# A change to a kernel

A Trainium2 kernel in Tile. Each change is traced through the code before it is run; then its result is given, and at the end why.

## The inputs

From the reference program:

~~~python
D_MODEL = 1024
BATCH = 1
SEQ = 512
DEPTH = 2
HEAD_DIM = 64
MIX_WIDTH = D_MODEL
ATT_Q_HEADS = (MIX_WIDTH // 2) // HEAD_DIM
ATT_KV_HEADS = 2
ATT_GROUP = ATT_Q_HEADS // ATT_KV_HEADS
ATT_WIDTH = ATT_Q_HEADS * HEAD_DIM
ATT_KV_WIDTH = ATT_KV_HEADS * HEAD_DIM
WINDOW = 128
BLOCK = 128
RWKV_HEADS = (MIX_WIDTH // 4) // HEAD_DIM
RWKV_WIDTH = RWKV_HEADS * HEAD_DIM
DECAY_LORA = 64
ICLR_LORA = 64
GATE_LORA = 128
RWKV_GN_EPS = 64e-5
CONV_WIDTH = MIX_WIDTH - ATT_WIDTH - RWKV_WIDTH
CONV_K = 3
ATT_PROJ_WIDTH = ATT_WIDTH + 2 * ATT_KV_WIDTH
RWKV_SIZES = (RWKV_WIDTH, RWKV_WIDTH, RWKV_WIDTH, DECAY_LORA, ICLR_LORA, GATE_LORA)
RWKV_PROJ_WIDTH = 3 * RWKV_WIDTH + DECAY_LORA + ICLR_LORA + GATE_LORA
CONV_PROJ_WIDTH = 3 * CONV_WIDTH
PROJ_WIDTH = ATT_PROJ_WIDTH + RWKV_PROJ_WIDTH + CONV_PROJ_WIDTH
D_FF = 2816
N_MOD = 9
EPS = 1e-6
kernel_name = "hymba_style_hybrid_swa_rwkv7_shortconv_macaron_adaln"
_drawn_inputs = setup_inputs
def setup_inputs(seed: int = 0) -> dict:
    key = jax.random.key(seed)
    ks = iter(jax.random.split(key, 32))
    nrm = lambda shape, s: jax.random.normal(next(ks), shape, jnp.float32) * s
    L, D = DEPTH, D_MODEL
    return {
        'x': nrm((BATCH, SEQ, D), 1.0),
        'c': nrm((BATCH, D), 1.0),
        'w_ada': nrm((L, D, N_MOD * D), 0.1 * D ** -0.5),
        'b_ada': nrm((L, N_MOD * D), 0.01),
        'g_ffn1': 1.0 + nrm((L, D), 0.05),
        'w_ffn1_in': nrm((L, D, 2 * D_FF), D ** -0.5),
        'w_ffn1_out': nrm((L, D_FF, D), D_FF ** -0.5),
        'g_mix': 1.0 + nrm((L, D), 0.05),
        'w_mix_in': nrm((L, D, PROJ_WIDTH), D ** -0.5),
        'w_mix_out': nrm((L, MIX_WIDTH, D), MIX_WIDTH ** -0.5),
        'att_q_gain': 1.0 + nrm((L, HEAD_DIM), 0.05),
        'att_k_gain': 1.0 + nrm((L, HEAD_DIM), 0.05),
        'att_sinks': nrm((L, ATT_Q_HEADS), 1.0),
        'rwkv_mu': jax.random.uniform(next(ks), (L, RWKV_PROJ_WIDTH), jnp.float32),
        'rwkv_w0': jax.random.uniform(next(ks), (L, RWKV_WIDTH), jnp.float32, -6.0, -1.0),
        'rwkv_w_w2': nrm((L, DECAY_LORA, RWKV_WIDTH), 0.1 * DECAY_LORA ** -0.5),
        'rwkv_a0': nrm((L, RWKV_WIDTH), 0.1),
        'rwkv_a_w2': nrm((L, ICLR_LORA, RWKV_WIDTH), 0.1 * ICLR_LORA ** -0.5),
        'rwkv_g_w2': nrm((L, GATE_LORA, RWKV_WIDTH), GATE_LORA ** -0.5),
        'rwkv_k_k': 1.0 + nrm((L, RWKV_WIDTH), 0.1),
        'rwkv_k_a': 1.0 + nrm((L, RWKV_WIDTH), 0.1),
        'rwkv_r_k': nrm((L, RWKV_HEADS, HEAD_DIM), 0.1),
        'rwkv_gn_w': 1.0 + nrm((L, RWKV_WIDTH), 0.05),
        'rwkv_gn_b': nrm((L, RWKV_WIDTH), 0.01),
        'conv_w': nrm((L, CONV_K, CONV_WIDTH), CONV_K ** -0.5),
        'g_ffn2': 1.0 + nrm((L, D), 0.05),
        'w_ffn2_in': nrm((L, D, 2 * D_FF), D ** -0.5),
        'w_ffn2_out': nrm((L, D_FF, D), D_FF ** -0.5),
    }
def setup_inputs(seed=0):
    import zlib
    import numpy as np
    out = dict(_drawn_inputs(seed))
    spreads = {}
    factors = {'att_q_gain': 6.777,
     'att_k_gain': 7.327,
     'att_sinks': 12.419,
     'rwkv_w_w2': 8.0,
     'rwkv_a0': 3.526,
     'rwkv_a_w2': 3.645,
     'rwkv_gn_w': 3.338,
     'rwkv_gn_b': 8.0}
    for name, (base, spread) in spreads.items():
        noise = np.random.default_rng([zlib.crc32(name.encode()), seed]).standard_normal(out[name].shape)
        drawn = base * np.exp(spread * noise) if base else spread * noise
        out[name] = __import__('jax').numpy.asarray(drawn.astype(out[name].dtype))
    for name, factor in factors.items():
        out[name] = (out[name] * factor).astype(out[name].dtype)
    return out
~~~

## The kernel

This version passes the check below. Parts that the changes do not touch are left out, as marked.

~~~python
import math
from contextlib import nullcontext
import concourse.bass as bass
import concourse.tile as tile
from concourse import mybir
from concourse._compat import with_exitstack
F32 = mybir.dt.float32
F32R = mybir.dt.float32r
I32 = mybir.dt.int32
AF = mybir.ActivationFunctionType
ALU = mybir.AluOpType
AXL = mybir.AxisListType
ORDER = mybir.DependencyInfo(mybir.DependencyClass.NoSync, mybir.DependencyReason.DATA)
SYNC = mybir.DependencyInfo(mybir.DependencyClass.Sync, mybir.DependencyReason.DATA)
P = 128
D = 1024
T = 512
L = 2
KD = D // P
FF = 2816
NF = FF // P
EPS = 1e-6
GN_EPS = 64e-5
NB = T // P
CH = 64
NC = T // CH
HB = math.exp(-0.5) / 2
BASE = 16
PAD = 24
GROUPS = ((0, 12), (12, 22))
STEP = 0.65
PACE = {"rwkv": 1.1, "att": 1.0, "LT": 1.0}
LOG = False
def _columns(spec):
    cols, n = {}, 0
    for name, w in spec:
        cols[name] = (n, n + w)
        n += w
    return cols, n
PAR, NPAR = _columns((
# ... lines 41 to 44 left out
CON, NCON = _columns((
# ... lines 46 to 49 left out
def trunk_kernel(ctx, tc, ins, out, layers=L, phases=("ffn1", "mix", "ffn2")):
    nc = tc.nc
    PSUM = bass.MemoryType.PSUM
    const = ctx.enter_context(tc.tile_pool(name="const", bufs=1))
    small_ = ctx.enter_context(tc.tile_pool(name="small", bufs=2))
    hp_ = ctx.enter_context(tc.tile_pool(name="hres", bufs=1))
    wp = ctx.enter_context(tc.tile_pool(name="wp", bufs=3))
    hnp = [ctx.enter_context(tc.tile_pool(name=n, bufs=KD)) for n in ("hnp", "hnp2")]
    sp = ctx.enter_context(tc.tile_pool(name="sp", bufs=2))
    ps = ctx.enter_context(tc.tile_pool(name="ps", bufs=4, space=PSUM))
    dram = ctx.enter_context(tc.tile_pool(name="dram", bufs=1, space=bass.MemoryType.DRAM))
    tt, stt, ts = nc.vector.tensor_tensor, nc.vector.scalar_tensor_tensor, nc.vector.tensor_scalar
    act, mm = nc.scalar.activation, nc.tensor.matmul
    def E(name="e", dt=F32):
        return sp.tile([P, T], dt, name=name, tag="e", bufs=4)
    BANKS = ("mm", "r0", "r1", "x")
    turn = [0]
    def psum(shape, name, tag="x"):
        return ps.tile(shape, F32, name=name, tag=tag, bufs=2)
    def psmm(tags=("mm",)):
        turn[0] += 1
        return psum([P, T], "ps_mm", tags[turn[0] % len(tags)])
    def weave(x):
        return x.rearrange("p (b a) -> p a b", b=2)
    def paired(acc):
        return acc.rearrange("p (a b) -> p a b", b=2)
    def inorder(x, parts=1):
        return x.rearrange("p (h b a) -> p h b a", h=parts, b=2) if parts > 1 else x.rearrange("p (b a) -> p b a", b=2)
    class Woven:
        def __init__(self, pt, parts=1):
            self.parts = parts
            how = ("p (h a b) -> p h b a", {"h": parts}) if parts > 1 else ("p (a b) -> p b a", {})
            self.view = pt.rearrange(how[0], b=2, **how[1])
        def like(self, x):
            return inorder(x, self.parts)
        def pieces(self, x):
            return [(self.view, self.like(x))] if self.parts == 1 else [(self.view[:, h], self.like(x)[:, h]) for h in range(self.parts)]
    def mm3(acc, w, k, x, sl, start, stop):
        wH, wL, xH, xL = w[0][:, k], w[1][:, k], weave(x[0][:, sl]), weave(x[1][:, sl])
        acc = paired(acc)
        mm(acc, wH, xH, start=start, stop=False)
        mm(acc, wH, xL, start=False, stop=False)
        latest["large"] = mm(acc, wL, xH, start=False, stop=stop)
    latest = {}
    def queue_behind(name):
        return tc.issue_after(latest[name].ins) if name in latest else nullcontext()
    def split(hi, lo, src, behind=None):
        a, d = behind or (None, None)
        with queue_behind(a):
            nc.scalar.copy(hi, src)
        with queue_behind(d):
            return nc.vector.tensor_sub(lo, src, hi.bitcast(F32))
    ALL = slice(0, T)
    HALVES = (slice(0, T // 2), slice(T // 2, T))
    rows = (slice(0, CH), slice(CH, P))
    cT = const.tile([P, KD], F32, name="cT")
    nc.sync.dma_start(cT, ins["cT"])
    con = const.tile([P, NCON], F32, name="con")
    nc.sync.dma_start(con[:, :P], ins["con"][:, :P])
    h = []
    for i in range(KD):
        t = hp_.tile([P, T], F32, name=f"h{i}")
        nc.sync.dma_start(t, ins["xT"][i])
        h.append(t)
    par = const.tile([P, L, NPAR], F32, name="par")
    nc.sync.dma_start(par, ins["par"])
    const.tile([P, PAD], F32, name="pad")
    cact = const.tile([P, KD], F32, name="cact")
    act(cact, cT, AF.Silu)
    ones_f = sp.tile([P, P], F32, name="ones_f", tag="e", bufs=4)
    nc.vector.memset(ones_f, 1.0)
    ones_r = const.tile([P, P], F32R, name="ones_r")
# ... lines 122 to 125 left out
    for name, v in (("eps", EPS), ("eps64", 64 * EPS), ("gneps", GN_EPS), ("nhb", -HB)):
        t = const.tile([P, 1], F32, name=f"v_{name}")
        nc.vector.memset(t, v)
        vals[name] = t
    def prm(l, name):
        a, b = PAR[name]
        return par[:, l, a:b]
    def cst(name):
        a, b = CON[name]
        return con[:, a:b]
    def rep(name, n):
        a = cst(name)
        return a.unsqueeze(1).to_broadcast([P, n, a.shape[1]])
    def rep2(name, n):
        a = cst(name)
        return a.unsqueeze(1).unsqueeze(1).to_broadcast([P, 2, n, a.shape[1]])
    mod = {}
    ada_turn = [0]
    todo = [(l, i, k) for l in range(layers) for i in range(9) for k in range(KD)][2 * KD :]
    def ada_dot(out_, w, crep):
        stt(w, w, 1.0, crep, ALU.mult, ALU.mult, accum_out=out_)
    def ada_crep(pool):
        c = pool.tile([P, D], F32, name="crep", tag="crep", bufs=1)
        nc.sync.dma_start(c, ins["crep"])
        act(c, c, AF.Silu)
        return c
    def ada_steps(pool, crep, n, behind=None):
        cols = []
        for l, i, k in todo[:n]:
            ada_turn[0] += 1
            w = pool.tile([P, D], F32, name="wada", tag=("first", "third", "sum1")[ada_turn[0] % 3], bufs=1)
            nc.gpsimd.dma_start(w, ins["wadaT"][l, i, k])
            cols.append(w)
        with tc.issue_after(behind.ins) if behind else nullcontext():
            for m, (w, (l, i, k)) in enumerate(zip(cols, todo)):
                if (l, i) not in mod:
                    mod[l, i] = const.tile([P, KD], F32, name=f"mod{l}_{i}")
                ada_dot(mod[l, i][:, k : k + 1], w, crep)
                k0 = k if m == 0 or k == 0 else k0
                if k == KD - 1 or m == len(todo[:n]) - 1:
                    v = mod[l, i][:, k0 : k + 1]
                    tt(v, v, prm(l, "b_ada")[:, i * KD + k0 : i * KD + k + 1], ALU.add)
        del todo[:n]
    def ada_until(pool, crep, l, i):
        while todo and todo[0] <= (l, i, KD - 1):
            ada_steps(pool, crep, 1)
    def new_ss():
        return sp.tile([P, T], F32, name="ss", tag="ss")
    def add_ss(ss, i, sl=ALL):
        if ss is None:
            return
        if i == 0:
            act(ss[:, sl], h[0][:, sl], AF.Square)
        else:
            sq = square(i, sl)
            latest["dve"] = tt(ss[:, sl], ss[:, sl], sq, ALU.add)
    def square(i, sl):
        sq = E("sq")[:, sl]
        latest["act"] = act(sq, h[i][:, sl], AF.Square)
        return sq
    def norm(l, g, ish, isc, ss):
        hn = [tuple(hnp[k // 4].tile([P, T], F32R, name=n, tag="hn") for n in ("hnH", "hnL")) for k in range(KD)]
        gm = small_.tile([P, KD], F32, name="gmod", tag="gmod")
        rstd = {}
        def scale(ks=slice(0, KD)):
            stt(gm[:, ks], mod[l, isc][:, ks], 1.0, prm(l, g)[:, ks], ALU.add, ALU.mult)
        def stats(sl, sqs):
            pt = psum([P, 2], "ps_ss")
            for b in range(2):
                cols = slice(b * P, (b + 1) * P)
                parts = [ss[:, sl][:, cols]] + [sq[:, cols] for sq in sqs]
                for n, x in enumerate(parts):
                    mm(pt[:, b : b + 1], x, ones[:, :1], start=n == 0, stop=n == len(parts) - 1)
            r = E("rstd")[:, :2]
            latest["act"] = act(r, pt, AF.Sqrt, bias=vals["eps"], scale=1.0 / D)
            latest["dve"] = nc.vector.reciprocal(r, r)
            rstd[sl.start] = r
        def spread(sl):
            r, pt = rstd[sl.start], psum([P, T // 2], "ps_rstd", "r0" if sl.start else "x")
            for b in range(2):
                mm(pt[:, b * P : (b + 1) * P], r[:, b : b + 1].to_broadcast([P, P]), cst("ident"), start=True, stop=True, is_transpose=True)
            rstd[sl.start] = pt
        def apply(sl, ks=range(KD)):
            for i in ks:
                a, b, sh = hn[i][0][:, sl], hn[i][1][:, sl], mod[l, ish][:, i : i + 1]
                t = E("hn_t")[:, : T // 2]
                stt(t, h[i][:, sl], gm[:, i : i + 1], rstd[sl.start], ALU.mult, ALU.mult)
                latest["act"] = latest["norm_act"] = act(a, t, AF.Identity, bias=sh)
                latest["dve"] = latest["norm_dve"] = stt(b, t, sh, a.bitcast(F32), ALU.add, ALU.subtract)
        return hn, scale, stats, spread, apply
    loads = []
    def load_w(src, n=KD, raw=None, pair=None, behind=None):
        w = raw or wp.tile([P, KD, P], F32, name="wraw", tag="wraw", bufs=2)
        wH, wL = pair or (wp.tile([P, KD, P], F32R, name=x, tag=x, bufs=4) for x in ("wH", "wL"))
        loads.append(nc.sync.dma_start(w[:, :n], src))
        split(wH[:, :n], wL[:, :n], w[:, :n], behind)
        return wH, wL
    def projector(srcs, hn, tags, pts=None, ahead=0, ready=(), first=("mm", "mm", "r1")):
        ws = list(ready)
        def fetch(n):
            places = {3: ("norm_act", "norm_dve"), 4: ("act", "dve")} if ready else {}
            ws.extend(load_w(s, behind=places.get(len(ws))) for s in srcs[len(ws) : n])
# ... lines 228 to 242 left out
        for n in range(n0, len(srcs)):
# ... lines 244 to 249 left out
            yield Woven(pt)
    def residual(pt, i, gate, ss, sl=ALL):
        hs = inorder(h[i][:, sl])
        done = stt(hs, Woven(pt).view, gate[:, i : i + 1], hs, ALU.mult, ALU.add)
        add_ss(ss, i, sl)
        return done
    def last_residual(pt, i, gate, ss, sl):
        residual(pt, i, gate, None, sl)
        return None if ss is None else square(i, sl)
    def ffn(l, w_in, w_pair, w_out, hn, im, ss, need, then, first, ready, coming):
        H2 = T // 2
        lo_, hi_ = HALVES
        with tc.tile_pool(name="act", bufs=1) as ap_:
            com = {n: tuple(ap_.tile([P, 4, H2], F32R, name=x, tag="com", bufs=8) for x in ("comH", "comL")) for n in ("P1", "P2", "T3", "T4")}
            n_first = 2 if first is None else 4
            tiles = (t for t in projector([w_in[l, j, g] for j in range(2 * n_first) for g in range(2)], hn, BANKS[:3], first, 1, ready) if t is not None)
            xs, waiting, done, after, second = {}, [], [None], [None], [None]
            def flush():
                for f in waiting:
                    done[0] = f()
                waiting.clear()
            def hl(w, add_to=None):
                pair = tuple(wp.tile([P, KD, P], F32R, name=x, tag=x, bufs=4) for x in ("wH", "wL"))
                parted = split(*pair, w)
                if add_to is not None:
                    with tc.issue_after(parted.ins):
                        tt(add_to, add_to, w, ALU.add)
                return pair
            def raw(src, tag=None):
                w = (ap_.tile if tag else wp.tile)([P, KD, P], F32, name=tag or "wraw", tag=tag or "wraw", bufs=1 if tag else 2)
                with tc.issue_after(after[0].ins) if after[0] else nullcontext():
                    nc.sync.dma_start(w, src)
                return w
            def plus(w, src):
                nc.gpsimd.dma_start(w, src, accum_op=ALU.add)
            def new_x(p):
                X = tuple(ap_.tile([P, 2, T], F32R, name=x, tag="act", bufs=12) for x in ("actH", "actL"))
                for i in range(2):
                    xs[2 * p + i] = tuple(x[:, i] for x in X)
                return X
            rows_, sums = [], {}
            def whole(n):
                for k in (2 * n, 2 * n + 4):
                    x = ap_.tile([P, 2, T], F32, name="x", tag="act", bufs=12)
                    for i in range(2):
                        tt(x[:, i], *(t.bitcast(F32) for t in hn[k + i]), ALU.add)
                    rows_.append(x)
            def combine(name):
# ... lines 298 to 300 left out
                q = sums["P2"] if name == "T4" else ap_.tile([P, 4, H2], F32, name="q", tag=tags[name], bufs=1)
# ... lines 302 to 315 left out
            def prod(pt, w, x, start):
                for i in range(2):
                    acc = paired(pt[:, i])
                    for k in range(4):
                        wH, wL = (t[:, 4 * i + k] for t in w)
                        xH, xL = weave(x[k][0]), weave(x[k][1])
                        mm(acc, wH, xH, start=start and i + k == 0, stop=False, skip_group_check=True)
                        mm(acc, wH, xL, start=False, stop=False, skip_group_check=True)
                        mm(acc, wL, xH, start=False, stop=k == 3, skip_group_check=True)
            def put(X, sl, x):
                nc.scalar.copy(X[0][:, :, sl], x)
                return tt(X[1][:, :, sl], x, X[0][:, :, sl].bitcast(F32), ALU.subtract)
            def pair_in(p):
                A = lambda g, kh: w_pair[l, p, g, kh]
                turns = ("r0", "r1") if p % 2 else ("r1", "r0")
                pD, pF, pG = (psum([P, 2, H2], n, t) for n, t in zip(("ps_d", "ps_f", "ps_g"), ("mm",) + turns))
                vD, vF, vG = (t.rearrange("p i (a b) -> p i b a", b=2) for t in (pD, pF, pG))
                flat = lambda t: t.rearrange("p i (b a) -> p i b a", b=2)
                X = new_x(p)
                half_ = lambda n: E(n).rearrange("p (i t) -> p i t", i=2)
                S = raw(A(1, 0), ("sum0", "sum1")[p % 2])
                plus(S, A(1, 1))
                with tc.issue_after(second[0].ins) if second[0] else nullcontext():
                    first_sum = hl(S)
                prod(pF, first_sum, P1, True)
                up = half_("up")
                nc.scalar.copy(flat(up), vF)
                a11 = raw(A(0, 0), "first")
                prod(pD, hl(a11, S), B11, True)
                s1 = half_("s1")
                copied = nc.scalar.copy(flat(s1), vD)
                flush()
                prod(pD, hl(S), P2, False)
                s2 = half_("s2")
                second[0] = nc.scalar.copy(flat(s2), vD)
                a12 = raw(A(0, 1))
                prod(pG, hl(a12, S), B21, True)
                gate = half_("gate")
                tt(flat(gate), vG, flat(s1), ALU.add)
                act(gate, gate, AF.Silu)
                S3 = raw(A(0, 0), "third")
                plus(S3, A(1, 0))
                prod(pD, hl(S3), T3, False)
                tt(flat(up), vD, flat(up), ALU.add)
                with tc.issue_after(copied.ins):
                    last = hl(S)
                prod(pF, last, B22, False)
                tt(flat(s2), vF, flat(s2), ALU.add)
                act(s2, s2, AF.Silu)
                tt(up, s2, up, ALU.mult)
                put(X, hi_, up)
                def rest():
                    prod(pD, hl(raw(A(1, 1))), T4, False)
                    tt(flat(gate), vD, flat(gate), ALU.mult)
                    return put(X, lo_, gate)
                waiting.append(rest)
            turn_ = [0]
            def pieces(i, g, j0, j1):
                n = (j1 - j0) // 2
                for k0 in (j0, j0 + n):
                    turn_[0] += 1
                    w = None
                    if g and (turn_[0] - 2 * KD - 1) % 6 > 1:
                        w = ap_.tile([P, KD, P], F32, name="wraw", tag="com", bufs=8)
                    elif not g and i < 7 and turn_[0] % 3 == 0:
                        w = ap_.tile([P, KD, P], F32, name="wraw", tag="sum0", bufs=1)
                    yield k0, n, load_w(w_out[l, i, :, k0 : k0 + n], n, w)
            when = {8 * (n_first == 4) + m: n for m, n in ((1, 0), (3, 1), (4, "P1"), (5, "P2"), (6, "T3"), (7, "T4"))}
            beside = lambda m: m in when and (combine if type(when[m]) is str else whole)(when[m])
            crep = ada_crep(ap_) if n_first == 4 else None
            for g, (j0, j1) in enumerate(GROUPS):
                for p in range(j0 // 2, j1 // 2):
                    if p < n_first:
                        X = new_x(p)
                        for j in (2 * p, 2 * p + 1):
# ... lines 391 to 393 left out
                            s = E("silu")
                            act(pg.like(s), pg.view, AF.Silu)
                            for seen, part in pu.pieces(s):
                                stt(part, part, -1.0, seen, ALU.mult, ALU.mult)
                            nc.scalar.copy(xs[j][0], s)
                            behind = tt(xs[j][1], s, xs[j][0].bitcast(F32), ALU.subtract)
                            beside(2 * j + 1)
                            if n_first == 4:
                                ada_steps(ap_, crep, (0, 0, 4, 4, 0, 3, 0, 0)[j], behind)
                    else:
                        after[0] = None if g or p > n_first + 1 else loads[-2]
                        pair_in(p)
                        after[0] = None
                flush()
                if g and ss is not None:
                    act(E("none")[:, :1], xs[j1 - 1][0][:, :1].bitcast(F32), AF.Sqrt, bias=vals["eps"], scale=0.0)
                if todo and not crep:
                    with tc.issue_after(loads[-1].ins):
                        crep = ada_crep(ap_)
                if g == 0:
                    cg = small_.tile([P, KD], F32, name="cg", tag="cg")
                    if n_first == 4:
                        ada_until(ap_, crep, l, im + 2)
                k1 = 0
                for i in range(KD - 2 * g):
                    if i < 7 - g:
                        many = 3 if not g else (2, 3, 3, 3, 3, 2)[i] if n_first == 4 else (3, 3, 3, 2, 2, 2)[i]
                        ada_steps(ap_, crep, many, done[0])
                    if g == 0:
                        k0, k1 = k1, KD if not todo or todo[0] > (l, im + 2, KD) else todo[0][2]
                        if k1 > k0:
                            ts(cg[:, k0:k1], mod[l, im + 2][:, k0:k1], -0.5, -0.5, ALU.mult, ALU.add)
                    pt = psmm(BANKS[:3])
                    for k0_, n, w in pieces(i, g, j0, j1):
                        for k in range(n):
                            mm3(pt, w, k, xs[k0_ + k], ALL, k0_ + k == j0, k0_ + k == j1 - 1)
                    done[0] = residual(pt, i, cg, ss if g else None)
            n = (j1 - j0) // 2
            last = {}
            for i in (6, 7):
                for j in (j0, j0 + n):
                    pair = tuple(ap_.tile([P, KD, P], F32R, name=x, tag="com", bufs=8) for x in ("wH", "wL"))
                    last[i, j] = load_w(w_out[l, i, :, j : j + n], n, None, pair)
            raws, nxt = [], []
            for w, t in zip(coming, ("first", "third", "sum1")):
                raws.append(ap_.tile([P, KD, P], F32, name="wraw", tag=t, bufs=1))
                loads.append(nc.sync.dma_start(raws[-1], w))
            def next_weights(n):
                for w in raws[len(nxt) : n]:
                    nxt.append(tuple(wp.tile([P, KD, P], F32R, name=x, tag=x, bufs=4) for x in ("wH", "wL")))
                    split(*nxt[-1], w, ("act", "dve"))
            ada_until(ap_, crep, *need)
            stats, spread, apply = then()
            sqs = []
# ... lines 448 to 469 left out
    def mix(l, hn, ss, mp, then, ready):
        wi, wo1, wo2 = ins["wmi"], ins["wmo1"], ins["wmo2"]
        def small(name, w, bufs=2):
            return mp.tile([P, w], F32, name=name, tag=name, bufs=bufs)
        def pair(name):
            pool = hnp[name in ("y4", "y5", "yr")]
            return tuple(pool.tile([P, T], F32R, name=name + n, tag="hn") for n in "HL")
        def S(q, name, shape=(P, T)):
            return mp.tile(list(shape), F32, name=f"{name}{q}", tag=f"s{q}", bufs=8)
        def U(q, name, shape):
            return mp.tile(shape, F32, name=f"{name}{q}", tag=f"u{q}", bufs=4)
        def EQ(q, name):
            return mp.tile([P, T], F32, name=name, tag=f"e{q}", bufs=2)
        def EA(name):
            return mp.tile([P, T], F32, name=name, tag="ea", bufs=3)
        def A(name):
            return mp.tile([P, T], F32, name=name, tag="att", bufs=2)
        def headsum(src, name, tag="x"):
            pt = psum([P, T], name, tag)
            mm(pt, cst("bones"), src, start=True, stop=True)
            return pt
        chunks = lambda t: t.rearrange("p (c t) -> p c t", t=CH)
        blocks = lambda t: t.rearrange("p (b c) -> p b c", c=P)
        lw = mp.tile([P, 2 * P], F32, name="lw", tag="lw")
        nc.sync.dma_start(lw, ins["lora"][l])
        mu, cwp = prm(l, "mu"), prm(l, "cw")
        cm = small_.tile([P, KD], F32, name="cm", tag="cg")
        ts(cm, mod[l, 5], 1.0, None, ALU.add)
        done = set()
        k_, r_, v_, yr = {}, {}, {}, {}
        got = {}
        def shifted(pt, j, z):
            act(pt.like(z), pt.view, AF.Copy, scale=got["om"][:, j : j + 1])
            w = T // (2 * pt.parts)
            for b in range(2 * pt.parts):
                later = z[:, b * w + 1 : min(b * w + w + 1, T)]
                seen = pt.view[:, b] if pt.parts == 1 else pt.view[:, b // 2, b % 2]
                stt(later, seen[:, : later.shape[1]], mu[:, j : j + 1], later, ALU.mult, ALU.add)
            return z
        lead = [None]
        def pe(*args, **kw):
            m = mm(*args, **kw)
            if lead[0] is not None:
                tc.add_manual_dep(m.ins, lead[0].ins.name, ORDER, reason="a step stands behind the large products before it")
                lead[0] = None
            return m
        def turn_(pt, x):
            for b in range(NB):
                pe(pt[:, b], x[:, b * P : (b + 1) * P], cst("ident"), start=True, stop=True, is_transpose=True)
# ... lines 519 to 535 left out
        def spread_heads(r, pts):
            for i, pt in enumerate(pts):
                for b in range(NB):
                    pe(pt[:, b * P : (b + 1) * P], r[:, i, b].rearrange("p g z -> p (g z)"), cst("ident"), start=True, stop=True, is_transpose=True)
            return pts
        def products():
            tiles = projector([wi[l, n] for n in range(20)], hn, ("mm",), ahead=1, ready=ready, first=("mm", "r1", "r1"))
            def tile_():
                pt = None
                while pt is None:
                    pt = next(tiles)
                    if pt is None:
                        yield
                return pt
            def large():
                lead[0] = latest["large"]
# ... lines 552 to 578 left out
            V = blocks(A("V"))
            nc.scalar.copy(V, pv)
            qr = mp.tile([P, 4, T], F32, name="qr", tag="qr")
# ... lines 582 to 622 left out
            gd = shifted((yield from tile_()), 7, mp.tile([P, T], F32, name="gd", tag="gd"))
# ... lines 624 to 627 left out
            for q in range(2):
# ... lines 629 to 634 left out
                cv = mp.tile([P, T], F32, name="conv_y", tag="cv", bufs=1) if q == 0 else EA("conv_y")
# ... lines 636 to 639 left out
                tt(pt.like(cv), pt.view, pt.like(cv), ALU.mult)
                yc.append(cv)
            xs = [pair(f"y{k}") for k in range(6)]
            for k in (4, 5):
                split(*xs[k], yc[k - 4])
            done.add("in")
            begun = [(load_w(wo1[l, i, :, :6], 6), psmm()) for i in range(2)]
            for i in range(2):
                for k in (4, 5):
                    mm3(begun[i][1], begun[i][0], k, xs[k], ALL, k == 4, False)
                    yield
            while "ya" not in done:
                yield "stuck"
            for k in range(4):
                split(*xs[k], qr[:, k])
            got["xs"] = xs
            ws = [w for w, _ in begun]
            for i in range(KD - 2):
                if i:
                    ws.append(load_w(wo1[l, i + 1, :, :6], 6) if i + 1 < KD - 2 else load_w(wo1[l, 6]))
                w, pt = ws[i], begun[i][1] if i < 2 else psmm()
                for k in (4, 5, 0, 1, 2, 3)[2 * (i < 2) :]:
                    mm3(pt, w, k, xs[k], ALL, k == 4, k == 3)
                    yield
                residual(pt, i, cm, None)
            last = [(6, ws[6], psmm()), (7, load_w(wo1[l, 7]), psmm())]
            got["last"] = last
            for i, w, pt in last:
# ... lines 668 to 671 left out
        def inverse():
            LT = got["LT"]
            NM = CH // BASE
            square = lambda t: t[:, : BASE * BASE].rearrange("p (t u) -> p t u", u=BASE)
            G, V_ = square(EQ(0, "G")), square(EQ(1, "inv"))
            NE, PM = 2 * NB, BASE * (CH + 1)
            PE_ = 2 * NM * PM
            dl = dram.tile([2 * NE * PE_], F32, name="dl", tag="dl", bufs=2)
            for q in range(2):
                own = dl[q * NE * PE_ : (q + 1) * NE * PE_].rearrange("(n x) -> n x", x=PE_)
                for c in range(2):
                    part = own[:, c * NM * PM :][:, : CH * CH].rearrange("n (p j) -> p n j", j=CH)
                    nc.gpsimd.dma_start(part, LT[q][rows[c]].rearrange("p e b t -> p (e b) t"))
            corner = dl.rearrange("(g y) -> g y", y=PM)[:, : BASE * CH].rearrange("g (r j) -> g r j", j=CH)
            nc.gpsimd.dma_start(G, corner[:, :, :BASE])
            nc.gpsimd.memset(V_, 0.0)
            nc.gpsimd.memset(V_.rearrange("p t u -> p (t u)")[:, :: BASE + 1], 1.0)
            yield 0, 12.0
            for s in range(BASE - 1):
                n = BASE - 1 - s
                t = mp.tile([P, BASE * BASE // 4], F32, name="elim", tag="elim", bufs=2)[:, : n * (s + 1)].rearrange("p (t u) -> p t u", u=s + 1)
# ... lines 693 to 696 left out
            C = EQ(0, "C").rearrange("p (q n u) -> p q n u", q=4, u=BASE)
            di = dram.tile([2 * NE, 2 * NM * BASE, BASE], F32, name="di", tag="di", bufs=2)
            nc.gpsimd.dma_start(di.rearrange("n (m t) u -> (n m) t u", t=BASE), V_)
            nc.gpsimd.dma_start(C[:, :2].rearrange("p q n u -> p (q n) u"), di.rearrange("n p u -> p n u"))
            C_ = [C[:, q] for q in range(2)]
            yield 0, 12.5
            T_, TT = ([S(q, n, (P, 2, NB, CH)) for q in range(2)] for n in ("T", "TT"))
# ... lines 704 to 711 left out
        def rwkv():
            lo, omka = got["lo"], got["omka"]
            cw = [slice(q * P, (q + 1) * P) for q in range(2)]
            R = ("r0", "r1")
# ... lines 716 to 718 left out
            def both():
                turn[0] ^= 1
                return (0, 1) if turn[0] else (1, 0)
            def banks(name):
                return [psum([P, T], name, R[q]) for q in range(2)]
            def sums(src, name, qs, tags=R):
                pt = [psum([P, T], name, t) for t in tags]
                for q in qs:
                    pe(pt[q], cst("bones"), src[q], start=True, stop=True)
                return pt
# ... lines 729 to 756 left out
            AR = [U(q, "AR", [P, 2, NC, CH]) for q in range(2)]
# ... lines 758 to 769 left out
            B_, K_ = ([U(q, n, [P, 2, NB, 2, CH]) for q in range(2)] for n in "BK")
# ... lines 771 to 785 left out
            def quarters(name, n=1, w=CH):
                return [[psum([P, n, NB, w], name, R[q]) for _ in range(2)] for q in range(2)]
            def gathered(pts, j):
                return [(slice(0, P), 0, pts[0][:, j])] + [(rows[c], 1, pts[1][rows[1 - c], j]) for c in range(2)]
            def invert():
                T_, TT = got["T"], got["TT"]
                X = [S(q, "X", (P, 2, NB, CH)) for q in range(2)]
                def each(q, pts, j, lhs, rhs):
                    for b, e, c in corners:
                        pe(pts[q][e][rows[c ^ e], j, b], lhs[q][rows[c], e, b], rhs[q][rows[c], e, b], start=True, stop=True)
# ... lines 796 to 816 left out
            LT = [B[:, :, :, 0] for B in B_]
# ... lines 818 to 824 left out
            AX = [U(q, "AX", [P, 2, NB, 2, CH]) for q in range(2)]
# ... lines 826 to 877 left out
            TT = got["TT"]
# ... lines 879 to 889 left out
            GT, N, RT = ([chunks(S(q, n)) for q in range(2)] for n in ("GT", "N", "RT"))
# ... lines 891 to 900 left out
            for q in qs:
                for c, pg in enumerate(pts[q]):
                    tt(GT[q][:, c::2], pg[:, 0], rep("i64", NB), ALU.add)
                    tt(N[q][:, c::2], pg[:, 1], pc[q][:, c::2].unsqueeze(2).to_broadcast([P, NB, CH]), ALU.mult)
# ... lines 905 to 918 left out
            for q in qs:
                for c, po in enumerate(pts[q]):
                    tt(RT[q][:, c::2], po[:, 0], AR[q][:, 1, c::2], ALU.add)
                    nc.scalar.copy(chunks(y[q])[:, c::2], po[:, 1])
            yield 3.0, 1.2
            for c in range(1, NC - 1):
                qs = both()
                pt = [psum([P, CH], "ps_s", R[q]) for q in range(2)]
# ... lines 927 to 943 left out
            gw = mp.tile([P, 2 * P], F32, name="gw", tag="lw")
            nc.sync.dma_start(gw, ins["gw2"][l])
            act(small("root", 1), sq[qs[1]][:, :1], AF.Sqrt, bias=vals["eps"], scale=0.0)
            yield 1.8, 3.2
# ... lines 948 to 961 left out
        def attention():
            kt, V, qr, rq = got["kt"], got["V"], got["qr"], got["rq"]
            snk = prm(l, "sinks").rearrange("p (i g) -> p g i", g=2)
            def scores(b):
                qs = slice(b * P, (b + 1) * P)
                both = [mp.tile([P, 4, P], F32, name="Sc", tag="Sc", bufs=2) for _ in range(2)]
# ... lines 968 to 1001 left out
            def together(m, other, kind=ORDER):
                if other is not None:
                    tc.add_manual_dep(m.ins, other.ins.name, kind, reason="both groups run together")
            def turned(b, Sc):
                pt = psum([P, 4, P], "ps_pt")
                for i in range(4):
                    pe(pt[:, i], Sc[:, i], cst("ident"), start=True, stop=True, is_transpose=True)
                both = []
                for name, src in (("mc", b), ("mp", b - 1))[: 1 + (b > 0)]:
                    t = E("p" + name)
                    made[0] = tt(t.rearrange("p (i q) -> p i q", q=P), pt, rep(name, 4), ALU.mult)
                    both.append((t, src))
                return both
# ... lines 1015 to 1039 left out
        while more or live:
            for n in [n for n in waiting if n in done]:
                live[n], ready_[n] = waiting.pop(n)(), clock
            n = min(live, key=ready_.get, default=None)
# ... lines 1044 to 1075 left out
        for i, w, pt in got["last"]:
# ... lines 1077 to 1080 left out
        for i, w, _ in got["last"]:
# ... lines 1082 to 1095 left out
    def normed(n, ss):
        l, p = seq[n]
        g, im = what[p]
        return norm(l, g, im, im + 1, ss)
    def begin(pool):
        hn = [tuple(hnp[k // 4].tile([P, T], F32R, name=n, tag="hn") for n in ("hnH", "hnL")) for k in range(KD)]
        g1 = prm(0, "g1")
        bsh, bsc = (prm(0, "b_ada")[:, i * KD : (i + 1) * KD] for i in range(2))
        col = {n: pool.tile([P, KD], F32, name=n, tag=n) for n in ("sc", "sh", "gb", "gm0", "sh0")}
        stt(col["gb"], bsc, 1.0, g1, ALU.add, ALU.mult)
        wa, wf, ws = {}, [], []
        def fetch(m):
            for n in (0, 2):
                w = pool.tile([P, 2, D], F32, name="wada", tag="wada", bufs=8)
                nc.sync.dma_start(w, ins["wa0"][m, :, n : n + 2])
                wa[m, n], wa[m, n + 1] = w[:, 0], w[:, 1]
        def fetch_w():
            j, g = divmod(len(wf), 2)
            w = pool.tile([P, KD, P], F32, name="wfirst", tag="wfirst", bufs=4)
            nc.sync.dma_start(w, ins["w1i"][0, j, g])
            wf.append(w)
        def split_w(n):
            pair = tuple(wp.tile([P, KD, P], F32R, name=x, tag=x, bufs=4) for x in ("wH", "wL"))
            split(*pair, wf[n])
            ws.append(pair)
        def scales(m):
            for n in range(2):
                k = slice(2 * m + n, 2 * m + n + 1)
                ada_dot(col["sc"][:, k], wa[m, n], crep)
                stt(col["gm0"][:, k], col["sc"][:, k], g1[:, k], col["gb"][:, k], ALU.mult, ALU.add)
        def shifts(m):
            k0, k1 = (slice(2 * m + n, 2 * m + n + 1) for n in range(2))
            ada_dot(col["sh"][:, k0], wa[m, 2], crep)
            tt(col["sh0"][:, k0], col["sh"][:, k0], bsh[:, k0], ALU.add)
            pt = psum([P, 1], "ps_ada")
            for k in range(KD):
                mm(pt, wa[m, 3][:, k * P : (k + 1) * P], cact[:, k : k + 1], start=k == 0, stop=k == KD - 1)
            tt(col["sh0"][:, k1], pt, bsh[:, k1], ALU.add)
        def normed(k):
            z = E("z")
            tt(z, h[k], rstd, ALU.mult)
            x = E("hn_t")
            act(x, z, AF.Identity, bias=col["sh0"][:, k : k + 1], scale=col["gm0"][:, k : k + 1])
            split(*hn[k], x)
        pw = psum([P, T], "ps_warm", "r1")
        wide = ones_r.unsqueeze(1).to_broadcast([P, 4, P])
        def warm(n):
            for _ in range(n):
                mm(pw.rearrange("p (a b) -> p a b", b=P), ones_r, wide, start=True, stop=True)
        warm(3)
        crep = pool.tile([P, D], F32, name="crep", tag="crep")
        for hf in range(2):
            pt = psum([P, 4, P], "ps_crep")
            for k in range(4):
                mm(pt[:, k], cT[:, 4 * hf + k : 4 * hf + k + 1].to_broadcast([P, P]), cst("ident"), start=True, stop=True)
            act(crep[:, hf * 512 : hf * 512 + 512], pt.rearrange("p k n -> p (k n)"), AF.Silu)
        fetch(0)
        fetch_w()
        fetch_w()
        fetch(1)
# ... lines 1156 to 1158 left out
        fetch(3)
        nc.sync.dma_start(con[:, P:], ins["con"][:, P:])
        warm(20)
        ss = new_ss()
        for i in range(KD):
            add_ss(ss, i)
        pt = psum([P, NB], "ps_ss")
# ... lines 1166 to 1168 left out
        r = pool.tile([P, NB], F32, name="rstd_t", tag="rstd_t")
        act(r, pt, AF.Sqrt, bias=vals["eps"], scale=1.0 / D)
# ... lines 1171 to 1183 left out
        for m in range(4):
# ... lines 1185 to 1187 left out
            elif m == 3:
                groups = [(n, 6 + k) for n in range(4) for k in range(2)]
            for g, (n, k) in enumerate(groups):
                mm3(pts[n], ws[n], k, hn[k], ALL, k == 0, k == KD - 1)
                if m < 3 and g == 1:
# ... lines 1193 to 1200 left out
    with tc.tile_pool(name="first", bufs=1) as fp:
        hn, first = begin(fp)
    ready = ()
    for n, (l, p) in enumerate(seq):
        im = what[p][1]
        coming = ()
        if n + 1 < len(seq):
            l1, p1 = seq[n + 1]
            coming = [ins["wmi"][l1, t] if p1 == "mix" else ins[p1.replace("ffn", "w") + "i"][l1, t // 2, t % 2] for t in range(3)]
        nss = new_ss() if n + 1 < len(seq) else None
        nxt = []
        def then():
            if nss is None:
                return [lambda *_: None] * 3
            nhn, scale, *steps = normed(n + 1, nss)
            nxt.append(nhn)
            scale()
            return steps
        if p == "mix":
            with tc.tile_pool(name="mix", bufs=1) as mp:
                ready = mix(l, hn, nss, mp, then, ready) or ()
        else:
            w, need = ("w1", (l, 7)) if p == "ffn1" else ("w2", (l + 1, 1))
            ready = ffn(l, ins[w + "i"], ins[w + "p"], ins[w + "o"], hn, im, nss, need, then, first, ready, coming)
        first = None
        hn = nxt[0] if nxt else None
    for i in range(KD):
        nc.sync.dma_start(out[i], h[i])
def lay_out(i):
    import numpy as np
    a = {}
    c = np.ascontiguousarray
    a["xT"] = c(i["x"][0].T).reshape(KD, P, T)
    a["cT"] = c(i["c"].reshape(KD, P).T)
    wT = i["w_ada"].reshape(L, D, 9, KD, P).transpose(0, 2, 3, 4, 1)
    a["wadaT"] = c(wT)
    last = i["w_ada"][0, :, :D].reshape(KD, P, 4, 2, P)[:, :, :, 1].transpose(2, 1, 0, 3).reshape(4, P, D)
    a["wa0"] = c(np.stack([wT[0, 1, ::2], wT[0, 1, 1::2], wT[0, 0, ::2], last], axis=2))
    a["crep"] = c(np.broadcast_to(i["c"].reshape(1, D), (P, D)))
    for n, w in (("w1", "w_ffn1_in"), ("w2", "w_ffn2_in")):
        a[n + "i"] = c(i[w].reshape(L, KD, P, 2, NF, P)[:, :, :, :, :8].transpose(0, 4, 3, 2, 1, 5))
        wp = i[w].reshape(L, 2, 4, P, 2, NF // 2, 2, P).transpose(0, 5, 4, 1, 3, 6, 2, 7)
        a[n + "p"] = c(wp.reshape(L, NF // 2, 2, 2, P, KD, P))
    for n, w in (("w1o", "w_ffn1_out"), ("w2o", "w_ffn2_out")):
        a[n] = c(i[w].reshape(L, NF, P, KD, P).transpose(0, 3, 2, 1, 4))
    pairs = np.concatenate([np.r_[g * CH : (g + 1) * CH] for t in range(4) for g in (t, 4 + t)])
    rw = lambda j: np.r_[768 + j * P : 768 + (j + 1) * P]
    cv = lambda j: np.r_[1792 + j * P : 1792 + (j + 1) * P]
    order = [rw(j) for j in (6, 2, 3)] + [np.r_[512:768], pairs] + [rw(j) for j in (0, 1, 4, 5, 7)]
    order += [cv(j) for j in (2, 4, 0, 3, 5, 1)]
    wm = i["w_mix_in"][:, :, np.concatenate(order)]
    a["wmi"] = c(wm.reshape(L, KD, P, 20, P).transpose(0, 3, 2, 1, 4))
    wo = i["w_mix_out"]
    w1 = wo[:, np.concatenate([pairs, np.r_[768:1024], np.r_[512:768]])]
    a["wmo1"] = c(w1.reshape(L, KD, P, KD, P).transpose(0, 3, 2, 1, 4))
    w2 = wo[:, 512:768, : 6 * P].reshape(L, 2, P, 2, 3, P)
    a["wmo2"] = c(w2.transpose(0, 3, 2, 4, 1, 5).reshape(L, 2, P, 6, P))
    a["lora"] = c(np.concatenate([i["rwkv_w_w2"], i["rwkv_a_w2"]], axis=1))
    a["gw2"] = c(i["rwkv_g_w2"])
    def cols(v, n):
        return v.reshape(L, n, P).transpose(2, 0, 1)
    def twice(v):
        return np.concatenate([v, v], axis=1).T[:, :, None]
    sinks = i["att_sinks"][:, [0, 4, 1, 5, 2, 6, 3, 7]]
    a["par"] = c(np.concatenate([
        cols(i["b_ada"], 72), cols(i["g_ffn1"], 8), cols(i["g_mix"], 8), cols(i["g_ffn2"], 8),
        twice(i["att_q_gain"]), twice(i["att_k_gain"]), np.broadcast_to(sinks[None], (P, L, 8)),
        cols(i["rwkv_mu"], 8), cols(i["rwkv_w0"], 2), cols(i["rwkv_a0"], 2), cols(i["rwkv_k_k"], 2),
        cols(i["rwkv_k_a"], 2), cols(i["rwkv_r_k"].reshape(L, 256), 2), cols(i["rwkv_gn_w"], 2),
        cols(i["rwkv_gn_b"], 2), cols(i["conv_w"].reshape(L, 768), 6),
    ], axis=2))
    r, s = np.arange(P)[:, None], np.arange(P)[None, :]
    u, v = r % CH, np.arange(CH)[None, :]
    def lower(k, u, v):
        return (u >> (k + 1) == v >> (k + 1)) & ((u >> k) & 1 == 1) & ((v >> k) & 1 == 0)
    con = [r == s, r // CH == s // CH, r // CH == np.arange(32)[None, :], (r == s) - (r // CH == s // CH) / CH, u < v, u <= v]
    con += [u // BASE == v // BASE, lower(4, u, v), lower(5, u, v)]
    con += [u == v, r <= s, r > s, s <= r]
    a["con"] = c(np.concatenate([np.asarray(x, np.float32) for x in con], axis=1))
    return a
def kernel(**inputs):
    import numpy as np
    import concourse.bacc as bacc
    from concourse.bass_utils import run_bass_kernel_spmd
    arrays = {"in_" + k: v for k, v in lay_out({k: np.asarray(v) for k, v in inputs.items()}).items()}
    nc = bacc.Bacc("TRN2", target_bir_lowering=False, num_devices=1)
    ins = {k[3:]: nc.dram_tensor(k, v.shape, mybir.dt.from_np(v.dtype), kind="ExternalInput").ap() for k, v in arrays.items()}
    out = nc.dram_tensor("out", (KD, P, T), F32, kind="ExternalOutput").ap()
    with tile.TileContext(nc) as tc:
        trunk_kernel(tc, ins, out)
    res = run_bass_kernel_spmd(nc, [arrays], core_ids=[0])
    return np.ascontiguousarray(res.results[0]["out"].reshape(D, T).T)[None]
~~~

## The check

Each version is built for the chip and then run in the instruction-level simulator with its race detector on. The run must end, and the outputs must be finite and agree with the reference within bounds. A version can fail by a data race, a semaphore race, a deadlock, NaN or inf, wrong values, a read of memory that it has not written, or a refusal by the build. The simulator fills memory that was never written with NaN and refuses most reads of bytes that still belong to an earlier tile. Tile gives a tile its slot at its first write; tiles of one tag take their slots in the order in which the code first writes them, while other ready work may be reordered; a deadlock over slots is found when the kernel is built.

## Change 1, to the kernel above

~~~diff
--- before.py
+++ after.py
@@ -144,28 +144,30 @@
     todo = [(l, i, k) for l in range(layers) for i in range(9) for k in range(KD)][2 * KD :]
     def ada_dot(out_, w, crep):
         stt(w, w, 1.0, crep, ALU.mult, ALU.mult, accum_out=out_)
+    silu_c = dram.tile([P, D], F32, name="silu_c", tag="silu_c")
     def ada_crep(pool):
         c = pool.tile([P, D], F32, name="crep", tag="crep", bufs=1)
-        nc.sync.dma_start(c, ins["crep"])
-        act(c, c, AF.Silu)
+        nc.sync.dma_start(c, silu_c)
         return c
-    def ada_steps(pool, crep, n, behind=None):
-        cols = []
-        for l, i, k in todo[:n]:
-            ada_turn[0] += 1
-            w = pool.tile([P, D], F32, name="wada", tag=("first", "third", "sum1")[ada_turn[0] % 3], bufs=1)
-            nc.gpsimd.dma_start(w, ins["wadaT"][l, i, k])
-            cols.append(w)
+    def ada_load(w):
+        nc.gpsimd.dma_start(w, ins["wadaT"][todo[0]])
+        return w, todo.pop(0)
+    def ada_sums(cols, crep, behind=None):
         with tc.issue_after(behind.ins) if behind else nullcontext():
-            for m, (w, (l, i, k)) in enumerate(zip(cols, todo)):
+            for m, (w, (l, i, k)) in enumerate(cols):
                 if (l, i) not in mod:
                     mod[l, i] = const.tile([P, KD], F32, name=f"mod{l}_{i}")
                 ada_dot(mod[l, i][:, k : k + 1], w, crep)
                 k0 = k if m == 0 or k == 0 else k0
-                if k == KD - 1 or m == len(todo[:n]) - 1:
+                if k == KD - 1 or m == len(cols) - 1:
                     v = mod[l, i][:, k0 : k + 1]
                     tt(v, v, prm(l, "b_ada")[:, i * KD + k0 : i * KD + k + 1], ALU.add)
-        del todo[:n]
+    def ada_steps(pool, crep, n, behind=None):
+        cols = []
+        for _ in todo[:n]:
+            ada_turn[0] += 1
+            cols.append(ada_load(pool.tile([P, D], F32, name="wada", tag=("first", "third", "sum1")[ada_turn[0] % 3], bufs=1)))
+        ada_sums(cols, crep, behind)
     def ada_until(pool, crep, l, i):
         while todo and todo[0] <= (l, i, KD - 1):
             ada_steps(pool, crep, 1)
@@ -399,7 +401,7 @@
                             behind = tt(xs[j][1], s, xs[j][0].bitcast(F32), ALU.subtract)
                             beside(2 * j + 1)
                             if n_first == 4:
-                                ada_steps(ap_, crep, (0, 0, 4, 4, 0, 3, 0, 0)[j], behind)
+                                ada_steps(ap_, crep, (0, 0, 4, 4, 0, 0, 0, 0)[j], behind)
                     else:
                         after[0] = None if g or p > n_first + 1 else loads[-2]
                         pair_in(p)
@@ -417,7 +419,7 @@
                 k1 = 0
                 for i in range(KD - 2 * g):
                     if i < 7 - g:
-                        many = 3 if not g else (2, 3, 3, 3, 3, 2)[i] if n_first == 4 else (3, 3, 3, 2, 2, 2)[i]
+                        many = 3 * (i < 6) if not g else (2, 3, 3, 3, 3, 2)[i] if n_first == 4 else (3, 3, 3, 2, 2, 2)[i]
                         ada_steps(ap_, crep, many, done[0])
                     if g == 0:
                         k0, k1 = k1, KD if not todo or todo[0] > (l, im + 2, KD) else todo[0][2]
@@ -661,7 +663,17 @@
                 for k in (4, 5, 0, 1, 2, 3)[2 * (i < 2) :]:
                     mm3(pt, w, k, xs[k], ALL, k == 4, k == 3)
                     yield
-                residual(pt, i, cm, None)
+                added = residual(pt, i, cm, None)
+                if i == 1:
+                    assert "o" in done
+                    cols = []
+                    crep = mp.tile([P, 2, D], F32, name="crep", tag="qr")[:, 0]
+                    nc.gpsimd.dma_start(crep, silu_c)
+                if i in (1, 4):
+                    cols += [ada_load(U(1, "wada", [P, D])) for _ in range(4 if i == 1 else 2)]
+                if i > 2:
+                    ada_sums(cols[:2], crep, added)
+                    del cols[:2]
             last = [(6, ws[6], psmm()), (7, load_w(wo1[l, 7]), psmm())]
             got["last"] = last
             for i, w, pt in last:
@@ -920,6 +932,7 @@
                 for c, po in enumerate(pts[q]):
                     tt(RT[q][:, c::2], po[:, 0], AR[q][:, 1, c::2], ALU.add)
                     nc.scalar.copy(chunks(y[q])[:, c::2], po[:, 1])
+            done.add("o")
             yield 3.0, 1.2
             for c in range(1, NC - 1):
                 qs = both()
@@ -1149,6 +1162,7 @@
             for k in range(4):
                 mm(pt[:, k], cT[:, 4 * hf + k : 4 * hf + k + 1].to_broadcast([P, P]), cst("ident"), start=True, stop=True)
             act(crep[:, hf * 512 : hf * 512 + 512], pt.rearrange("p k n -> p (k n)"), AF.Silu)
+        nc.gpsimd.dma_start(silu_c, crep)
         fetch(0)
         fetch_w()
         fetch_w()
@@ -1220,7 +1234,7 @@
             with tc.tile_pool(name="mix", bufs=1) as mp:
                 ready = mix(l, hn, nss, mp, then, ready) or ()
         else:
-            w, need = ("w1", (l, 7)) if p == "ffn1" else ("w2", (l + 1, 1))
+            w, need = ("w1", (l, 6)) if p == "ffn1" else ("w2", (l + 1, 1))
             ready = ffn(l, ins[w + "i"], ins[w + "p"], ins[w + "o"], hn, im, nss, need, then, first, ready, coming)
         first = None
         hn = nxt[0] if nxt else None
@@ -1236,7 +1250,6 @@
     a["wadaT"] = c(wT)
     last = i["w_ada"][0, :, :D].reshape(KD, P, 4, 2, P)[:, :, :, 1].transpose(2, 1, 0, 3).reshape(4, P, D)
     a["wa0"] = c(np.stack([wT[0, 1, ::2], wT[0, 1, 1::2], wT[0, 0, ::2], last], axis=2))
-    a["crep"] = c(np.broadcast_to(i["c"].reshape(1, D), (P, D)))
     for n, w in (("w1", "w_ffn1_in"), ("w2", "w_ffn2_in")):
         a[n + "i"] = c(i[w].reshape(L, KD, P, 2, NF, P)[:, :, :, :, :8].transpose(0, 4, 3, 2, 1, 5))
         wp = i[w].reshape(L, 2, 4, P, 2, NF // 2, 2, P).transpose(0, 5, 4, 1, 3, 6, 2, 7)
~~~

### Trace

**1. Hunks, in order.**
- `silu_c`: a new DRAM tile [P, D] in pool `dram`, with its own tag. `ada_crep` loads it instead of `ins["crep"]` and drops its Silu.
- `ada_steps` is divided into `ada_load` (pops `todo`) and `ada_sums`. Tags stay first/third/sum1.
- First ffn: three columns at j = 5 become none.
- Group 0: `3 * (i < 6)` replaces 3 for i up to 6.
- `products`: `residual`'s result is kept. crep goes into tag `qr`, and six wada tiles into tag `u1`. `assert "o" in done` is added.
- `rwkv`: `done.add("o")` after the RT loop.
- `begin`: a gpsimd DMA writes `silu_c` from crep.
- The ffn1 need becomes `(l, 6)`.
- Host array `crep` is removed.

**2. Does `silu_c` hold the right bytes before the first read?** In `begin` the product takes `cT[:, k]` broadcast to [P, P] as the stationary operand and `ident` as the moving one. So out[m, n] = cT[n, k] = c[128k + n], since `cT` is c.reshape(KD, P).T. Two Silu activations fill columns 0–511 and 512–1023. The array is therefore silu(c) repeated over the partitions, which is what the removed host broadcast followed by `act(c, c, AF.Silu)` gave. The added `nc.gpsimd.dma_start(silu_c, crep)` follows both activations in code. The first read is `crep = ada_crep(ap_)` in the first ffn, traced after `begin` returns.

The Trainium skill's DMA page warns that two DMAs are not ordered by sharing engines and that only the completion semaphore orders them. Here the write is on the gpsimd queue and the reads are on sync or gpsimd. `silu_c` is a pool tile, so its read-after-write is tracked and waited for. It is written once, and no other tile carries its tag. The source crep lies in pool `first`, and its release includes the DMA as an accessor, so later pools cannot overwrite it early. This holds.

**3. Does any use of `ins["crep"]` survive?** The only printed one was in `ada_crep`, now replaced. `begin` builds its own.

**4. Does the split of `ada_steps` keep the pairing?** `for _ in todo[:n]` iterates a copy, so popping is safe. `ada_load` evaluates `ins["wadaT"][todo[0]]` before `todo.pop(0)`, and a tuple index equals `[l, i, k]`. Each pair carries its own triple, so `zip` is not needed. For four columns (0,2,0..3): k0 = 0 at m = 0, and the bias add at m = 3 covers 0:4. The next four set k0 = 4 and add over 4:8. An empty list does nothing. Unchanged in effect.

**5. Are enough columns made, layer 0?** `todo` starts at (0,2,0).
- The j loop gives 4 + 4 = 8, completing (0,2), which `ada_until(…, l, im + 2)` wants.
- Group 0 gives 6 × 3 = 18.
- Group 1 gives 2+3+3+3+3+2 = 16.

The total is 42: items 2 to 6 (40 columns) plus (0,7,0) and (0,7,1). `need` (0,6) is met. The six left, (0,7,2..7), must come from mix.

**6. What does mix make?** The loop is i = 0..5.
- i = 1: four loads, (7,2)..(7,5).
- i = 3: sums of (7,2), (7,3), leaving two.
- i = 4: two loads, (7,6), (7,7), so four are held; sums of (7,4), (7,5).
- i = 5: sums of (7,6), (7,7).

The bias slices are 2:4, 4:6 and 6:8, with none added twice. `todo[0]` becomes (0,8,0). The tile `mod0_7` was created in the ffn, so no write lands in a missing tile.

**7. Later phases.** ffn2 of layer 0 needs (1,1). From (0,8,0) it does 18 + (3+3+3+2+2+2 = 15) = 33, ending with (1,3,1) next; 24 were required. Its `cg` at i = 0 sees `todo[0]` = (0,8,3) and makes columns 0:3; i = 1 makes 3:6; i = 2 sees (1,0,1) and makes 6:8. Each precedes the residual that reads it.

Layer 1's ffn1 has n_first = 2 and does another 33: index 25 + 33 = 58, which is (1,7,2). Six are again left for mix, exactly what it makes. The last ffn2 takes 3+3+2 for (1,8), and its calls then find `todo` empty. The counts close on both layers.

**8. Does the rotation of tags shift against the `pair_in` tiles?** The j = 5 change removes three turns and i = 6 removes three more. Both are multiples of three, so layer 0 keeps its phase. In layer 1 too, each removed group is three. No new tag order arises among first, third and sum1.

**9. Can the wada tiles sit in `u1`?** AR is 2·8·64 = 1024 floats; B, K and AX are 2·4·2·64 = 1024. wada is [P, 1024], so the 4 KiB slots do not grow. The printed lines show four `U(1)` tiles for four buffers: AR, B, K, AX. The four new tiles replace them after every accessor is done. The last printed AR read is `AR[q][:, 1, c::2]` in the RT loop, immediately before `done.add("o")`, and the assertion makes that trace precede the loads. The printed scan prepares GT, N and RT in `S` tiles. Lines 927–943 and 948–961 are left out, so a later U access there is not decided.

**10. Do tiles 5 and 6 deadlock?** They need the slots of tiles 1 and 2. Those are freed by the i = 3 dots, traced earlier and held behind `added` of i = 3. That residual needs wo1 products over xs 0..5, not these tiles. There is no cycle.

**11. crep in tag `qr`.** [P, 2, D] is 2048 floats and qr is [P, 4, T], 2048 floats: equal. qr is last read in print by `split(*xs[k], qr[:, k])`, after "ya" is done. Only half 0 of the new tile is written and only half 0 is read. `[:, 0]` is [P, D], matching w. VectorE takes two SBUF inputs starting at partition 0, and `accum_out` as before.

**12. Is `added` a real instruction?** `residual` returns `done`, the stt on the vector engine, even with ss None. `ada_sums` traces only vector instructions, so the edge points backwards only.

**13. Can the assertion fail?** It depends on how the pacing loop interleaves rwkv and products, lines 1044 to 1075, which are left out. Products are held until "ya" and then yield ten or more times before i = 1 ends. The exact clock cannot be formed. Similarly, the place where mix calls `then()`, which reads `mod[l, 7]`, is left out; the printed tail handles `got["last"]` after the loop, and products fills that after i = 5.

**14. Weighing.** No printed line yields a fault. The riskiest new access is the wada load into `u1` while rwkv still runs, closed by the AR read standing before `done.add("o")` together with the assertion. The remaining doubt is that assertion under unseen pacing, or a hidden late use of a U tile. The forecast is that the version passes.

Verdict before the run: it passes the check (chance of passing: 86 in 100).

### Result

The version passed the check.

## Why change 1 passed

A near version read memory that it had not written, or went out of bounds:

~~~text
RuntimeError: Attempt to read data for sbuf tensor mod0_7_3363 (id: 466) accessed memory that's partially uninitialized
~~~

From that version to this one:

~~~diff
--- before.py
+++ after.py
@@ -667,8 +667,9 @@
                 if i == 1:
                     assert "o" in done
+                    cols = []
                     crep = mp.tile([P, 2, D], F32, name="crep", tag="qr")[:, 0]
                     nc.gpsimd.dma_start(crep, silu_c)
                 if i in (1, 4):
-                    cols = [ada_load(U(1, "wada", [P, D])) for _ in range(4 if i == 1 else 2)]
+                    cols += [ada_load(U(1, "wada", [P, D])) for _ in range(4 if i == 1 else 2)]
                 if i > 2:
                     ada_sums(cols[:2], crep, added)
~~~

The easiest place to break is the column bookkeeping in `products`. `ada_load` pops a column off `todo` when its DMA is issued, so a tile that later falls out of `cols` is never summed and nothing asks for that column again. In layer 0 the first ffn makes 8 + 18 + 16 = 42 columns, up to (0,7,1). With `need` lowered to `(l, 6)`, mix must make (0,7,2) to (0,7,7).

At i = 1 four columns are loaded, and at i = 3 `ada_sums(cols[:2], crep, added)` consumes two. At i = 4 `cols += [...]` adds two behind the two still held. The sums at i = 4 and i = 5 then fill columns 4:6 and 6:8.

The near version had `cols = [ada_load(...)...]`. At i = 4 this threw away (0,7,4) and (0,7,5), summed (0,7,6) and (0,7,7), and left i = 5 with an empty list. Columns 4 and 5 of `mod0_7` stayed unwritten, which fits the message "sbuf tensor mod0_7_3363 ... partially uninitialized". The reader is likely `scale()`, through `mod[l, isc]`. The rule comes from the code, where popping is not computing, and from the message.

On a chip. No chip run of this version is shown, and a pass in the simulator leaves that open.

The trace in hindsight. The forecast was right. Step 6 decided it, with steps 5 and 7 giving the counts; recounted, 42 and 33 hold, and six columns are left for mix in both layers. Step 13 is false in "then yield ten or more times before i = 1 ends": after "ya" the slice `[2 * (i < 2) :]` leaves four pieces for i = 0 and four for i = 1, so eight yields. Steps 9 and 13 leaned on left-out lines. The pass settles that the assertion holds under the real pacing, and that no left-out use of `u1` or read of `mod[l, 7]` trips the checker.

To carry over. When a work list is popped at load time and summed later, run the held list through every trip, including the one that refills it while entries remain, and check that each popped column is summed before its tile is read.
